# A change to a kernel

A Trainium2 kernel in Tile for eight cores. Each change is traced through the code before it is run; then its result is given, and at the end why.

## The inputs

From the reference program:

~~~python
D_MODEL = 1024
BATCH = 1
SEQ = 512
DEPTH = 2
N_EVEN = (DEPTH + 1) // 2
N_ODD = DEPTH // 2
NORM_EPS = 1e-6
D_FF = 4 * D_MODEL
LRU_WIDTH = D_MODEL // 2
LRU_BLOCKS = 8
LRU_BLOCK = LRU_WIDTH // LRU_BLOCKS
CONV_WIDTH = 4
LRU_C = 8.0
RWKV_WIDTH = D_MODEL // 2
RWKV_HEAD = 64
RWKV_HEADS = RWKV_WIDTH // RWKV_HEAD
DECAY_LORA = 64
AAA_LORA = 64
GATE_LORA = 128
RWKV_LN_EPS = 64e-5
RWKV_COLS = 3 * RWKV_WIDTH + DECAY_LORA + AAA_LORA + GATE_LORA
AB_IN = 2 * LRU_WIDTH + RWKV_COLS
RET_HEADS = 4
RET_QK = D_MODEL
RET_V = 2 * D_MODEL
RET_DK = RET_QK // RET_HEADS
RET_DV = RET_V // RET_HEADS
RET_CHUNK = 128
RET_EPS = 1e-6
ROPE_BASE = 10000.0
RET_IN = 2 * RET_QK + 2 * RET_V
kernel_name = "hybrid_rglru_rwkv7_retention_trunk"
~~~

## The kernel

This version passes the check below. Parts that the changes do not touch are left out, as marked.

~~~python
import numpy as np
import concourse.bass as bass
from concourse import mybir
AF = mybir.ActivationFunctionType
OP = mybir.AluOpType
BF = mybir.dt.bfloat16
F32 = mybir.dt.float32
AX = mybir.AxisListType
RG = [list(range(8))]
ALL = ("core_a", "core_b", "hbm")
try:
    import ml_dtypes
    NPBF = ml_dtypes.bfloat16
except ImportError:
    import jax.numpy as _jnp
    NPBF = _jnp.bfloat16
def input_shard_spec():
    v = (None, ALL)
    return {
        "x": (None, ALL, None),
        "ffn_w_in": (None, None, ALL),
        "ffn_w_out": (None, ALL, None),
# ... lines 23 to 61 left out
def kernel(tc, ins, outs):
    nc = tc.nc
    out = outs[0]
    V, S, G, PE = nc.vector, nc.scalar, nc.gpsimd, nc.tensor
# ... lines 66 to 70 left out
    with tc.sbuf_pool(name="sb", bufs=1) as pool, tc.psum_pool(name="ps", bufs=8) as pp:
# ... lines 72 to 74 left out
        def T(shape, dt=F32, tag=None, bufs=1, main=False):
            cnt[0] += 1
            n = tag or ("t%d" % cnt[0])
            return (pool if main else cur[0]).tile(list(shape), dt, name="%s_%d" % (n, cnt[0]), tag=n, bufs=bufs)
        def P(shape=(128, 512), dt=F32):
            cnt[0] += 1
            return pp.tile(list(shape), dt, name="p%d" % cnt[0], tag="ps")
        pid = nc.sync.partition_id()
        def table(name):
            tc.keep_in_program_order(nc.scalar.preload_act_table_set(name))
        LNEXP, TANH = "natural_log_exp_and_others", "exp_and_others"
        def a2a(dst, src):
            with tc.collective(replica_groups=RG, shared_outs=[dst], sems=1) as co:
                (recv,) = co.sems
                inc = co.remote_dma_broadcast_einops(dst, src, remote_sem=recv, rearrange="R P S F -> S P R F")
                co.wait_inc(recv, inc, acquire=[dst])
        def allgather(*pairs):
            dsts = [d for d, _ in pairs]
            with tc.collective(replica_groups=RG, shared_outs=dsts, sems=len(pairs)) as co:
                incs = [co.remote_dma_broadcast_einops(d, s, remote_sem=sem, repeat="R P F -> S P R F")
                        for (d, s), sem in zip(pairs, co.sems)]
                for d, sem, inc in zip(dsts, co.sems, incs):
                    co.wait_inc(sem, inc, acquire=[d])
        class Exchange:
            def __init__(self, dsts):
                self.dsts = dsts
                self.cm = tc.collective(replica_groups=RG, shared_outs=dsts, sems=len(dsts))
                self.co = self.cm.__enter__()
                self.sems = list(self.co.sems)
                self.inc = {}
            def a2a(self, i, src):
                self.inc[i] = self.co.remote_dma_broadcast_einops(self.dsts[i], src, remote_sem=self.sems[i], rearrange="R P S F -> S P R F")
            def ag(self, i, src):
                self.inc[i] = self.co.remote_dma_broadcast_einops(self.dsts[i], src, remote_sem=self.sems[i], repeat="R P F -> S P R F")
            def wait(self):
                for i, inc in self.inc.items():
                    self.co.wait_inc(self.sems[i], inc, acquire=[self.dsts[i]])
                self.cm.__exit__(None, None, None)
        def flat(ap):
            return ap.rearrange("p k t -> p (k t)")
        def bc(g, n):
            return g.unsqueeze(2).to_broadcast([128, g.shape[1], n])
        def rowb(r, k):
            return r.unsqueeze(1).to_broadcast([128, k, r.shape[1]])
# ... lines 119 to 122 left out
        MUS, MUI, MLS = cst[:, 0:128], cst[:, 128:256], cst[:, 256:384]
        EYE, NEYE, BLK = cst[:, 384:512], cst[:, 512:640], cst[:, 640:768]
        SHUP, SHDN = cst[:, 768:896], cst[:, 896:1024]
        CEN = cst[:, 1024:1152]
# ... lines 127 to 135 left out
        names = ["rwkv_w0", "rwkv_a0", "rwkv_k_k", "rwkv_k_a", "rwkv_r_k", "lru_ba", "lru_bx", "lru_lambda", "lru_conv_b"]
        W0, A0, KK, KA, RK, BA, BX, LAM, CB, CW = range(10)
        MR, MK, MV, MDW, MDG = 13, 14, 15, 16, 17
        g2 = T([128, 64], BF)
        lnwb = T([128, 2, 64], BF)
        def load_w(o, base):
            nc.sync.dma_start(out=abw[:, :, o:o + 64], in_=wsrc[:, :, bass.ds(pid * 64 + base, 64)])
        nc.sync.dma_start(out=xo[:], in_=ins["x"][0, :, :])
        table(LNEXP)
        nc.sync.dma_start(out=EYE, in_=cst_d[:, 384:512])
        nc.sync.dma_start(out=gr0[:], in_=ins["norm_mix_pre"][:, :].rearrange("l (k p) -> (l k) p", p=128))
        nc.sync.dma_start(out=abw[:, :, 320:576], in_=wsrc[:, :, 2560:2816])
# ... lines 148 to 158 left out
        def load_rest():
            for j, base in ((2, 512), (0, 1024), (1, 2048)):
                nc.sync.dma_start(out=abw2[:, :, j, :], in_=wsrc[:, :, bass.ds(pid * 64 + base, 64)])
            nc.sync.dma_start(out=cst[:, 512:1152], in_=cst_d[:, 512:1152])
            nc.sync.dma_start(out=cst[:, 0:384], in_=cst_d[:, 0:384])
            for j, n in enumerate(["norm_mix_post", "norm_ffn_pre", "norm_ffn_post"]):
                nc.sync.dma_start(out=gr[j * 16:(j + 1) * 16, :], in_=ins[n][:, :].rearrange("l (k p) -> (l k) p", p=128))
            nc.sync.dma_start(out=g2[:], in_=ins["rwkv_g2"][0, :, :])
            nc.sync.dma_start(out=lnwb[:, 0, :], in_=ins["rwkv_ln_w"][0:1, :].partition_broadcast(128))
            nc.sync.dma_start(out=lnwb[:, 1, :], in_=ins["rwkv_ln_b"][0:1, :].partition_broadcast(128))
        abo = T([128, 8, 1024], BF, main=True)
        fi, fo = [], []
        for l in range(2):
            a = T([128, 8, 512], BF, main=True)
            b = T([128, 4, 1024], BF, main=True)
            fi.append(a)
            fo.append(b)
        rw = T([128, 8, 4, 256], BF, main=True)
        rot = T([128, 2, 512], BF, main=True)
        dmk = T([128, 3, 256], BF, main=True)
        ro = T([128, 16, 1024], BF, main=True)
        def load_in(l):
            nc.sync.dma_start(out=fi[l][:], in_=ins["ffn_w_in"][l, :, :].rearrange("(k p) c -> p k c", p=128))
        def load_out(l):
            nc.sync.dma_start(out=fo[l][:], in_=ins["ffn_w_out"][l, :, :].rearrange("(k p) c -> p k c", p=128))
        def load_ro(j):
            rosrc = ins["ret_w_out"][0, :, :].rearrange("(k p) c -> p k c", p=128)
            nc.sync.dma_start(out=ro[:, j * 4:(j + 1) * 4, :], in_=rosrc[:, j * 4:(j + 1) * 4, :])
# ... lines 187 to 206 left out
        def warm(n, w=512):
            pw_ = P()
            for i in range(n):
                PE.matmul(pw_[:, 0:w], ones[:], wones[:, 0:w], start=True, stop=True)
# ... lines 211 to 223 left out
        X = Exchange([xa[0][:].rearrange("p r k t -> p r (k t)"), la[:].rearrange("p r a t -> p r (a t)"), xa[1][:].rearrange("p r k t -> p r (k t)")])
# ... lines 225 to 229 left out
        V.tensor_tensor(ss[:, 2:3], ss[:, 0:1], ss[:, 1:2], OP.add)
        act(ss[:, 3:4], ss[:, 2:3], AF.Ln, scale=1.0 / 1024, bias=EPS[0:64])
        act(ss[:, 3:4], ss[:, 3:4], AF.Exp, scale=-0.5)
        dgl = T([64, 64], BF)
        V.tensor_scalar(dgl[:], EYE[0:64, 0:64], ss[:, 3:4], None, OP.mult)
        pxo = P((128, 8, 64), BF)
        for kt in range(8):
            PE.transpose(pxo[:, kt, :], xo[:, kt * 128:(kt + 1) * 128], EYE[0:64, 0:64])
        pg = P((128, 128), BF)
        PE.transpose(pg[:, 0:16], gr0[:], EYE[0:16, 0:16])
        gv = T([128, 4, 2, 8], main=True)
        gvf = gv[:].rearrange("p a l k -> p (a l k)")
# ... lines 242 to 244 left out
        for kt in range(8):
            i, o = ((0, kt) if kt < 4 else (1 + (kt - 4) // 2, kt % 2))
            PE.matmul(px[i][:, o, :], xo[:, kt * 128:(kt + 1) * 128], dgl[:], start=(o == 0), stop=True, skip_group_check=True)
        V.tensor_tensor(xn[:, 0:4, :], px[0][:], bc(gv[:, 0, 0, 0:4], 64), OP.mult)
        X.ag(0, flat(xn[:, 0:4, :]))
        V.tensor_tensor(xn[:, 4:6, :], px[1][:], bc(gv[:, 0, 0, 4:6], 64), OP.mult)
        for kt in (6, 7):
            act(xn[:, kt, :], px[2][:, kt - 6, :], AF.Copy, scale=gv[:, 0, 0, kt:kt + 1])
        warm(4, 128)
        plo = P((128, 2, 64))
        lo = T([128, 2, 64], BF)
        for a_ in range(2):
            for kt in range(8):
                PE.matmul(plo[:, a_, :], abw[:, kt, 320 + a_ * 128:448 + a_ * 128], xn[:, kt, :], start=(a_ == 0 and kt == 0), stop=(kt == 7), skip_group_check=True)
        V.tensor_copy(lo[:], plo[:])
        X.ag(1, lo[:].rearrange("p a t -> p (a t)"))
        X.ag(2, flat(xn[:, 4:8, :]))
        act(h[:], pxo[:], AF.Copy)
        X.wait()
        G.tensor_copy(abw2[0:1, 0, :, 0:1], la[0:1, 0, 0, 0:3].unsqueeze(2))
# ... lines 265 to 267 left out
        for hh in range(2):
# ... lines 269 to 274 left out
        for hh in range(2):
            PE.matmul(pv[hh * 64:hh * 64 + 64, :], vr[:], EYE[0:32, 0:32], start=True, stop=False, skip_group_check=True)
        PE.matmul(pv[:, MDW:MDW + 2], vdg[:], EYE[0:2, 0:2], start=False, stop=True, skip_group_check=True)
        vec = T([128, 32])
        V.tensor_copy(vec[:], pv[:])
        def vc(i):
            return vec[:, i:i + 1]
        om = T([128, 8])
        V.tensor_scalar(om[:, 0:5], vec[:, MR:MR + 5], -1.0, 1.0, OP.mult, OP.add)
        hv = T([128, 8])
        V.tensor_scalar(hv[:], vec[:, 0:8], 0.5, None, OP.mult)
        okh = T([128, 1])
        V.tensor_scalar(okh[:], vc(KA), -0.5, 1.0, OP.mult, OP.add)
        lm = T([128, 4])
        act(lm[:, 0:1], vc(LAM), AF.Abs)
        act(lm[:, 1:2], lm[:, 0:1], AF.Exp, scale=-1.0)
        act(lm[:, 2:3], lm[:, 1:2], AF.Ln, bias=1.0)
        V.tensor_scalar(lm[:, 3:4], vc(LAM), -1.0, 0.0, OP.mult, OP.max)
        cc = T([128, 2])
# ... lines 294 to 298 left out
        def group(col, halo, part=None, ps=None):
            ps = ps or P()
            for kt in (range(8) if part is None else range(part * 4, part * 4 + 4)):
                w = abw2[:, kt, col, :] if col < 3 else abw[:, kt, col:col + 64]
                xk = xa[kt // 4][:, :, kt % 4, :]
                for hh in range(2):
                    PE.matmul(ps[hh * 64:hh * 64 + 64, 3:259].rearrange("p (r t) -> p r t", r=4), w, xk[:, hh * 4:hh * 4 + 4, :],
                              start=(kt == 0), stop=(kt == 7), skip_group_check=True)
                if halo:
                    PE.matmul(ps[64:128, 3 - halo:3], w, xk[:, 3, 64 - halo:64], start=False, stop=(kt == 7), skip_group_check=True)
            if halo and part != 0:
                PE.matmul(ps[0:64, 3 - halo:3], w, z3[:, 0:halo], start=False, stop=True, skip_group_check=True)
            return ps
        def mix(ps, mi, dt=F32):
            t1 = T([128, 256], tag="mixt", bufs=3)
            act(t1[:], ps[:, 3:259], AF.Copy, scale=om[:, mi - MR:mi - MR + 1])
            o = T([128, 256], dt)
            V.scalar_tensor_tensor(o[:], ps[:, 2:258], vc(mi), t1[:], OP.mult, OP.add)
            return o
        def mix_lo(a_, mi, E):
            o = T([128, 8, 64], BF)
            c = la[:, :, a_, :]
            if a_ == 0:
                V.tensor_scalar(o[:], c, om[:, mi - MR:mi - MR + 1], None, OP.mult)
            else:
                act(o[:], c, AF.Copy, scale=om[:, mi - MR:mi - MR + 1])
            E.scalar_tensor_tensor(o[:, :, 1:64], c[:, :, 0:63], vc(mi), o[:, :, 1:64], OP.mult, OP.add)
            E.scalar_tensor_tensor(o[:, 1:8, 0], c[:, 0:7, 63], vc(mi), o[:, 1:8, 0], OP.mult, OP.add)
            return o[:].rearrange("p r t -> p (r t)")
        def half_mm(wi, rhs):
            ps = P()
            for hh in range(2):
                hs = slice(hh * 64, hh * 64 + 64)
                PE.matmul(ps[hs, 0:256], w2[hs, wi, :], rhs[hs, :], start=True, stop=True)
            return ps
        def lora_mm(wi, rows, rhs):
            ps = P()
            for hh in range(2):
                PE.matmul(ps[hh * 64:hh * 64 + 64, 0:256], w2[rows, wi, :], rhs[:, hh * 256:hh * 256 + 256], start=True, stop=True)
            return ps
        def t2(ap):
            return ap.rearrange("p (j t) -> p j t", j=2)
        order.__exit__(None, None, None)
        order = tc.manual_schedule(engines={mybir.EngineType.SP, mybir.EngineType.Activation, mybir.EngineType.PE, mybir.EngineType.DVE})
        order.__enter__()
        def dup(src):
            ps = P((128, 128))
            for hh in range(2):
                PE.matmul(ps[hh * 64:hh * 64 + 64, :], EYE[0:64, 0:64], src[:].rearrange("p a c -> p (a c)"), start=True, stop=True)
            return ps
        w2 = T([128, 4, 64], BF)
        ax_ps = group(192, 3, 0)
        dwa = mix_lo(0, MDW, V)
        tdw = T([64, 512], BF)
        dgt = [T([128, 8, 64], BF) for _ in range(2)]
        cg = la[:, :, 1, :]
        act(dgt[0][:], cg, AF.Copy, scale=om[:, MDG - MR:MDG - MR + 1])
        act(tdw[:], dwa[0:64], AF.Tanh)
        act(dgt[1][:], cg, AF.Copy, scale=vc(MDG))
        G.tensor_tensor(dgt[0][:, :, 1:64], dgt[0][:, :, 1:64], dgt[1][:, :, 0:63], OP.add)
        G.tensor_tensor(dgt[0][:, 1:8, 0], dgt[0][:, 1:8, 0], dgt[1][:, 0:7, 63], OP.add)
        dg = dgt[0][:].rearrange("p r t -> p (r t)")
        pw2 = dup(w2h)
        V.tensor_copy(w2[:, 0:2].rearrange("p a c -> p (a c)"), pw2[:])
        group(192, 3, 1, ax_ps)
        k_ps = group(64, 1, 0)
        pw = lora_mm(0, slice(0, 64), tdw)
        pa = lora_mm(1, slice(64, 128), dwa[64:128])
        lw = T([128, 256])
        act(lw[:], pw[:, 0:256], AF.Tanh, scale=0.5, bias=hv[:, W0:W0 + 1])
        cva = [T([128, 256]) for _ in range(4)]
        def conv(j):
            V.scalar_tensor_tensor(cva[j + 1][:], ax_ps[:, j:j + 256], vc(CW + j), cva[j][:], OP.mult, OP.add)
        V.tensor_scalar(cva[0][:], ax_ps[:, 3:259], vc(CW + 3), vc(CB), OP.mult, OP.add)
        conv(0)
        conv(1)
        group(64, 1, 1, k_ps)
        def mix_copy(ps, mi):
            t1 = T([128, 256], tag="mixt", bufs=3)
            act(t1[:], ps[:, 3:259], AF.Copy, scale=om[:, mi - MR:mi - MR + 1])
            return t1
        def mix_add(ps, mi, t1, dt=F32):
            o = T([128, 256], dt)
            V.scalar_tensor_tensor(o[:], ps[:, 2:258], vc(mi), t1[:], OP.mult, OP.add)
            return o
        k1 = mix_copy(k_ps, MK)
        th = T([128, 256])
        act(th[:], pa[:, 0:256], AF.Tanh, scale=0.5, bias=hv[:, A0:A0 + 1])
        act(dg, dg, AF.Tanh, scale=0.5)
        ce = -0.5 * float(np.exp(-0.5))
        V.tensor_scalar(lw[:], lw[:], ce, ce, OP.mult, OP.add)
        L = T([128, 256])
        V.tensor_tensor_scan(L[:], onesf[:], lw[:], 0.0, OP.mult, OP.add)
        L4 = L[:].rearrange("p (q t) -> p q t", t=64)
        Lm = T([128, 4])
        V.tensor_copy(Lm[:], L4[:, :, 32:33].rearrange("p q o -> p (q o)"))
        Lr = T([128, 256])
        V.tensor_tensor(Lr[:].rearrange("p (q t) -> p q t", t=64), L4, Lm[:].unsqueeze(2).to_broadcast([128, 4, 64]), OP.subtract)
        kp1 = T([128, 256])
        G.tensor_scalar(kp1[:], th[:], hv[:, KA:KA + 1], okh[:], OP.mult, OP.add)
        Lx = T([128, 256])
        G.tensor_tensor(Lx[:], Lr[:], lw[:], OP.subtract)
        conv(2)
        cvb = T([128, 256], BF)
        V.tensor_copy(cvb[:], cva[3][:])
        ag_ps = group(2, 0)
        pw2 = dup(w2x)
        r_ps = group(0, 1)
        v_ps = group(1, 1)
        agx, ag2 = T([128, 256]), T([128, 256])
        act(agx[:], ag_ps[:, 3:259], AF.Copy)
        act(ag2[:], ag_ps[:, 3:259], AF.Square)
        act(w2[:, 2:4].rearrange("p a c -> p (a c)"), pw2[:], AF.Copy)
        r1 = mix_copy(r_ps, MR)
        G.tensor_scalar(ag2[:], ag2[:], 0.044715, 1.0, OP.mult, OP.add)
        G.tensor_tensor(ag2[:], ag2[:], agx[:], OP.mult)
        eP, eN, eX = T([128, 256]), T([128, 256]), T([128, 256])
        act(eN[:], Lr[:], AF.Exp, scale=-1.0)
        act(eP[:], Lr[:], AF.Exp)
        act(eX[:], Lx[:], AF.Exp)
        v1 = mix_copy(v_ps, MV)
        kx = mix_add(k_ps, MK, k1)
        pr = half_mm(2, cvb)
        pi = half_mm(3, cvb)
        Tr, Ti, T2 = T([128, 256]), T([128, 256]), T([128, 256])
        act(Tr[:], pr[:, 0:256], AF.Tanh, scale=0.5, bias=hv[:, BA:BA + 1])
        kk2 = T([128, 256], BF)
        act(kk2[:], kx[:], AF.Square, scale=vc(KK))
        act(T2[:], Tr[:], AF.Tanh, scale=cc[:, 0:1], bias=cc[:, 0:1])
        act(Ti[:], pi[:, 0:256], AF.Tanh, scale=0.5, bias=hv[:, BX:BX + 1])
        pk = P()
        PE.matmul(pk[:, 0:256], BLK, kk2[:], start=True, stop=True)
        rx = mix_add(r_ps, MR, r1)
        bf_ = T([128, 256])
        V.scalar_tensor_tensor(bf_[:], th[:], 1.0, kx[:], OP.add, OP.mult)
        kp = T([128, 256])
        V.tensor_tensor(kp[:], kp1[:], kx[:], OP.mult)
        kt_ = T([128, 256], BF)
        V.tensor_tensor(kt_[:], kp[:], eN[:], OP.mult)
        ZR = T([128, 2, 2, 128], BF)
        V.tensor_tensor(ZR[:, :, 1, :], t2(rx[:]), t2(eP[:]), OP.mult)
        V.scalar_tensor_tensor(bf_[:], bf_[:], hv[:, KK:KK + 1], eN[:], OP.mult, OP.mult)
        agt = T([128, 256])
        act(agt[:], ag2[:], AF.Tanh, scale=0.7978845608028654)
        table(LNEXP)
        kn = T([128, 256])
        V.tensor_scalar(kn[:], pk[:, 0:256], 1e-24, None, OP.max)
        act(kn[:], kn[:], AF.Ln, scale=float(2.0 ** 30))
        act(kn[:], kn[:], AF.Exp, scale=-0.5, bias=C15)
        sdg = T([128, 512], BF)
        G.tensor_scalar(sdg[:], dg, 0.5, 0.5, OP.mult, OP.add)
        zf = T([128, 256])
        V.scalar_tensor_tensor(zf[:], kx[:], vc(KK), eX[:], OP.mult, OP.mult)
        vx = mix_add(v_ps, MV, v1, BF)
        pg = P((128, 128), BF)
        PE.transpose(pg[:, 0:48], gr[:], EYE[0:48, 0:48])
        V.tensor_copy(gvf[:, 16:64], pg[:, 0:48])
        rkb = T([128, 256], BF)
        V.scalar_tensor_tensor(rkb[:], rx[:], vc(RK), kp[:], OP.mult, OP.mult)
        iu = T([128, 256])
        V.scalar_tensor_tensor(iu[:], Ti[:], 1.0, cva[3][:], OP.add, OP.mult)
        gel = T([128, 256])
        V.scalar_tensor_tensor(gel[:], agt[:], 1.0, agx[:], OP.add, OP.mult)
        bt = T([128, 256], BF)
        V.tensor_tensor(bt[:], bf_[:], kn[:], OP.mult)
        V.tensor_tensor(ZR[:, :, 0, :], t2(zf[:]), t2(kn[:]), OP.mult)
        la, lb = T([128, 256]), T([128, 256])
        pt = P((128, 3, 2, 128), BF)
        def tok_t(n, src):
            for j in range(2):
                PE.transpose(pt[:, n, j, :], src[:, j * 128:(j + 1) * 128], EYE)
        warm(10, 128)
        psv = P((128, 2, 128))
        for j in range(2):
            PE.matmul(psv[:, j, :], vx[:, j * 128:(j + 1) * 128], CEN, start=True, stop=True)
        tok = T([128, 4, 2, 2, 64], BF)
        act(tok[:, 3].rearrange("p b c d -> p b (c d)"), psv[:], AF.Copy)
        tok_t(0, vx)
        tok_t(2, kt_)
        warm(12, 128)
        MLB = MLS.unsqueeze(1).to_broadcast([128, 2, 128])
        BT = T([128, 2, 2, 2, 128], BF)
        KT = T([128, 2, 2, 2, 128], BF)
        A0_ = T([128, 2, 2, 128], BF)
        psB, psK, psA = [P((128, 2, 2, 128)) for _ in range(2)], [P((128, 2, 2, 128)) for _ in range(2)], [P((128, 2, 128)) for _ in range(2)]
        def pair_mm(dst, lhs, rhs):
            for j in range(2):
                for hh in range(2):
                    hs = slice(hh * 64, hh * 64 + 64)
                    js = slice(j * 128, j * 128 + 128)
                    PE.matmul(dst[hh][:, j], lhs(hs, js, j), rhs(hs, js, j), start=True, stop=True)
        pair_mm(psB, lambda hs, js, j: bt[hs, js], lambda hs, js, j: ZR[hs, j, :, :])
        pair_mm(psA, lambda hs, js, j: ZR[hs, j, 0, :], lambda hs, js, j: bt[hs, js])
        pair_mm(psK, lambda hs, js, j: kt_[hs, js], lambda hs, js, j: ZR[hs, j, :, :])
        tok_t(1, bt)
        MUB = MUS.unsqueeze(1).to_broadcast([128, 2, 128])
        MIB = MUI.unsqueeze(1).to_broadcast([128, 2, 128])
        for hh in range(2):
            V.tensor_tensor(BT[:, hh, :, 0, :], psB[hh][:, :, 0, :], MUB, OP.mult)
            V.tensor_tensor(A0_[:, hh], psA[hh][:], MLB, OP.mult)
        for hh in range(2):
            V.tensor_tensor(KT[:, hh, :, 0, :], psK[hh][:, :, 0, :], MUB, OP.mult)
        raw = T([128, 2, 2, 2, 128], BF)
        for hh in range(2):
            act(raw[:, 0, hh], psB[hh][:, :, 1, :], AF.Copy)
        for hh in range(2):
            V.tensor_copy(raw[:, 1, hh], psK[hh][:, :, 1, :])
        psX = [P((128, 2, 128)) for _ in range(2)]
        X = [T([128, 2, 128], BF, tag="X%d" % hh, bufs=2) for hh in range(2)]
        A = {(hh, j): (BT[:, hh, j, 0, :], A0_[:, hh, j]) for hh in range(2) for j in range(2)}
        levels = [A]
        def square(p, order_, engines):
            if len(levels) < p + 2:
                levels.append({})
            for hh, j in order_:
                at, an = levels[p][hh, j]
                pn = P((128, 2, 128))
                n = 2 if p < 4 else 1
                PE.matmul(pn[:, 0, :], an, at, start=True, stop=True)
                if n == 2:
                    PE.matmul(pn[:, 1, :], at, an, start=True, stop=True)
                t = T([128, 2, 128], BF, tag="pow%d%d" % (hh, j), bufs=3)
                if engines[hh, j]:
                    act(t[:, 0:n], pn[:, 0:n], AF.Copy)
                else:
                    V.tensor_copy(t[:, 0:n], pn[:, 0:n])
                levels[p + 1][hh, j] = (t[:, 0, :], t[:, 1, :])
        def evac_x(hh, on_act=True):
            t = T([128, 2, 128], BF, tag="X%d" % hh, bufs=2)
            if on_act:
                act(t[:], psX[hh][:], AF.Copy)
            else:
                V.tensor_copy(t[:], psX[hh][:])
            X[hh] = t
        def apply(p):
            for hh in range(2):
                for j in range(2):
                    PE.matmul(psX[hh][:, j, :], levels[p][hh, j][0], X[hh][:, j], start=False, stop=True, skip_group_check=True)
        X = [None, None]
        HJ = [(0, 0), (0, 1), (1, 0), (1, 1)]
        HJ2 = [(0, 1), (0, 0), (1, 1), (1, 0)]
        on_hh = {k: k[0] == 0 for k in HJ}
        on_j = {k: k[1] == 0 for k in HJ}
        for hh in range(2):
            hs = slice(hh * 64, hh * 64 + 64)
            for j in range(2):
                PE.matmul(psX[hh][:, j, 0:64], ZR[hs, j, 0, :], NEYE[hs, hh * 64:hh * 64 + 64], start=(j == 0), stop=True, skip_group_check=True)
        square(0, HJ, on_j)
        warm(4, 128)
        for hh in range(2):
            for j in range(2):
                PE.matmul(psX[hh][:, j, 64:128], KT[:, hh, j, 0, :], tok[:, 3, j, hh, :], start=False, stop=True, skip_group_check=True)
        act(la[:], T2[:], AF.Ln, scale=2.0, bias=TINY)
        act(lb[:], T2[:], AF.Ln, bias=1.0)
        G.tensor_tensor(la[:], la[:], lb[:], OP.subtract)
        square(1, HJ[0:2], on_j)
        evac_x(0)
        square(1, HJ[2:4], on_j)
        evac_x(1)
        V.tensor_copy(tok[:, 0:3].rearrange("p a b c d -> p (a b c d)"), pt[:].rearrange("p a b c -> p (a b c)"))
        G.tensor_tensor(BT[:, 0, :, 1, :], raw[:, 0, 0], MIB, OP.mult)
        G.tensor_tensor(BT[:, 1, :, 1, :], raw[:, 0, 1], MIB, OP.mult)
        apply(0)
        psg = P((128, 2, 2, 64))
        for hh in range(2):
            for j in range(2):
                PE.matmul(psg[:, hh, j, :], sdg[:, hh * 256 + j * 128:hh * 256 + (j + 1) * 128], g2[:], start=True, stop=True)
        evac_x(0)
        evac_x(1)
        psb = P((128, 2, 2))
        for j in range(2):
            PE.matmul(psb[:, j, :], rkb[:, j * 128:(j + 1) * 128], BLK[:, 0:128:64], start=True, stop=True)
        square(2, HJ2, on_j)
        bon = T([128, 2, 2])
        V.tensor_copy(bon[:], psb[:])
        bv = T([128, 2, 2, 64])
        G.tensor_tensor(bv[:], tok[:, 0].rearrange("p j h c -> p h j c"),
                        bon[:].rearrange("p j h -> p h j").unsqueeze(3).to_broadcast([128, 2, 2, 64]), OP.mult)
        G.tensor_tensor(bv[:].rearrange("p h j c -> p (h j) c"), bv[:].rearrange("p h j c -> p (h j) c"),
                        lnwb[:, 1, :].unsqueeze(1).to_broadcast([128, 4, 64]), OP.add)
        act(la[:], la[:], AF.Exp, scale=0.5, bias=LQ)
        aL = T([128, 256])
        act(aL[:], Tr[:], AF.Exp, scale=cc[:, 1:2], bias=cc[:, 1:2])
        dr = T([128, 256])
        G.tensor_tensor(dr[:], la[:], iu[:], OP.mult)
        D = T([128, 4])
        dd = T([128, 4])
        V.tensor_tensor(dd[:, 1:4], Lm[:, 1:4], Lm[:, 0:3], OP.subtract)
        le = T([128, 2], F32)
        V.tensor_tensor(le[:, 0:1], L[:, 255:256], Lm[:, 3:4], OP.subtract)
        leh = T([128, 2], BF)
        V.tensor_copy(leh[:, 0:1], le[:, 0:1])
        V.tensor_tensor(le[:, 1:2], le[:, 0:1], leh[:, 0:1], OP.subtract)
        V.tensor_copy(leh[:, 1:2], le[:, 1:2])
        apply(1)
        warm(6, 128)
        G.tensor_tensor(KT[:, 0, :, 1, :], raw[:, 1, 0], MIB, OP.mult)
        G.tensor_tensor(KT[:, 1, :, 1, :], raw[:, 1, 1], MIB, OP.mult)
        evac_x(0)
        evac_x(1, False)
        pl = P()
        PE.matmul(pl[:, 0:1], SHUP, leh[:, 0:1], start=True, stop=False)
        PE.matmul(pl[:, 0:1], SHUP, leh[:, 1:2], start=False, stop=True)
        square(3, HJ2, on_j)
        V.tensor_tensor(dd[:, 0:1], pl[:, 0:1], Lm[:, 0:1], OP.add)
        act(D[:], dd[:], AF.Exp)
# ... lines 605 to 609 left out
        evac_x(1)
        square(4, HJ2, on_j)
        hl = T([128, 256])
        V.tensor_tensor_scan(hl[0:64, :], aL[0:64, :], dr[0:64, :], 0.0, OP.mult, OP.add)
# ... lines 614 to 627 left out
        def chunk(c):
            ch = c % 2
            return c // 4, (c // 2) % 2, ch, slice(ch * 64, ch * 64 + 64), slice((c // 4) * 64, (c // 4) * 64 + 64)
        def pre_n(c):
            hh, j, ch, ts_, sh = chunk(c)
            d = c + 1
            new = (ch, d // 4) not in fresh
            fresh.add((ch, d // 4))
            PE.matmul(psN[ch][chunk(d)[4], d % 4, :], tok[ts_, 2, j, hh, :], tok[ts_, 3, j, hh, :], start=new, stop=False, skip_group_check=True)
        def pre_m(c):
            hh, j, ch, ts_, sh = chunk(c)
            PE.matmul(psM[ch][sh, c % 4, :], EYE[ts_, ts_], EYE[ts_, ts_], start=(c in (1, 2, 4, 5)), stop=False, skip_group_check=True)
        def pre_y(hh, j):
            PE.matmul(psY[hh, j], KT[:, hh, j, 1, :], tok[:, 3, j, hh, :], start=(hh, j) != (0, 1), stop=False, skip_group_check=True)
        evac_x(0)
        evac_x(1)
# ... lines 644 to 661 left out
        def jc(ap):
            return ap.rearrange("p j (c t) -> p j c t", c=2)
        G.tensor_tensor(jc(rD[:]), jc(ZR[:, :, 1, :]), D[:].rearrange("p (j c) -> p j c", c=2).unsqueeze(3).to_broadcast([128, 2, 2, 64]), OP.mult)
        for c in range(1, 7):
            pre_m(c)
# ... lines 667 to 671 left out
        MT = T([128, 4, 64], BF)
        St = T([128, 4, 64], BF)
        def map_n(c):
            hh, j, ch, ts_, sh = chunk(c)
            d = c + 1
            PE.matmul(psN[ch][chunk(d)[4], d % 4, :], tok[ts_, 1, j, hh, :], X[hh][ts_, j, 64:128], start=False, stop=(c == 0), skip_group_check=True)
        def map_m(c):
            hh, j, ch, ts_, sh = chunk(c)
            PE.matmul(psM[ch][sh, c % 4, :], X[hh][ts_, j, 0:64], tok[ts_, 1, j, hh, :], start=False, stop=True, skip_group_check=True)
        def mt(*cs):
            for c in cs:
                hh, j, ch, ts_, sh = chunk(c)
                V.tensor_scalar(MT[sh, c % 4, :], psM[ch][sh, c % 4, :], D[sh, c % 4:c % 4 + 1], None, OP.mult)
        def step(c):
            hh, j, ch, ts_, sh = chunk(c)
            dh, d = chunk(c + 1)[4], c + 1
            if c > 0:
                PE.matmul(psN[ch][dh, d % 4, :], MT[sh, c % 4, :], St[sh, c % 4, :], start=False, stop=True, skip_group_check=True)
            act(St[dh, d % 4, :], psN[ch][dh, d % 4, :], AF.Copy)
        psE = P((128, 2, 128))
        ET = T([128, 2, 128], BF)
        def e_mm():
            for j in range(2):
                for hh in range(2):
                    hs = slice(hh * 64, hh * 64 + 64)
                    PE.matmul(psE[hs, j, :], X[hh][:, j, 0:64], BT[:, hh, j, 1, :], start=True, stop=True)
        def e_out():
            for q in (1, 2, 3, 0):
                ts_ = slice((q % 2) * 64, (q % 2) * 64 + 64)
                V.scalar_tensor_tensor(ET[:, q // 2, ts_], psE[:, q // 2, ts_], D[:, q:q + 1], rD[:, q // 2, ts_], OP.mult, OP.add)
        def y_mm(hh, j):
            PE.matmul(psY[hh, j], BT[:, hh, j, 1, :], X[hh][:, j, 64:128], start=False, stop=True, skip_group_check=True)
        def state_y(c):
            hh, j, ch, ts_, hs = chunk(c)
            PE.matmul(psY[hh, j][ts_, :], ET[hs, j, ts_], St[hs, c % 4, :], start=False, stop=True, skip_group_check=True)
        yv = T([128, 2, 2])
        ysq = T([128, 2, 2, 64])
        yt = T([128, 2, 2, 64], BF)
        def fin_sq(hh, j):
            act(ysq[:, hh, j, :], psY[hh, j], AF.Square, accum_out=yv[:, hh, j:j + 1])
        def fin_n(hh, j0, j1):
            act(yv[:, hh, j0:j1], yv[:, hh, j0:j1], AF.Ln, scale=1.0 / 64, bias=LNEPS)
            act(yv[:, hh, j0:j1], yv[:, hh, j0:j1], AF.Exp, scale=-0.5)
            for j in range(j0, j1):
                V.scalar_tensor_tensor(yt[:, hh, j, :], psY[hh, j], yv[:, hh, j:j + 1], gw[:, hh, j, :], OP.mult, OP.mult)
        def gb_mm(ps, hh, js):
            for i, j in enumerate(js):
                PE.matmul(ps[64:128, i * 128:(i + 1) * 128], gb[:, hh, j, :], EYE, start=(i == 0), stop=False, skip_group_check=True)
        def fin_t(ps, hh, js):
            n = len(js) * 128
            for i, j in enumerate(js):
                PE.matmul(ps[64:128, i * 128:(i + 1) * 128], yt[:, hh, j, :], EYE, start=False, stop=True, skip_group_check=True)
            c0 = hh * 256 + js[0] * 128
            V.tensor_copy(p0f[64:128, c0:c0 + n], ps[64:128, 0:n])
# ... lines 726 to 772 left out
        fin_sq(1, 0)
        act(p0f[0:64, 256:512], psh[0:64, 0:256], AF.Copy)
        gb_mm(pyt[2], 1, (1,))
        warm(3, 128)
# ... lines 777 to 784 left out
        HV = [slice(0, 4), slice(4, 8)]
        HT = [slice(0, 32), slice(32, 64)]
        def hg_old(g):
            o = T([128, 8, 64], F32, tag="hgo", bufs=1)
            G.tensor_tensor(o[:], h[:], bc(g, 64), OP.mult)
            return o
        def rstd(ps, w, sl=None):
            r = T([128, w], F32, tag="r%d" % w, bufs=2)
            act(r[:], ps, AF.Ln, scale=1.0 / 1024, bias=EPS)
            act(r[:], r[:], AF.Exp, scale=-0.5)
            return r
        def post_send(pm, gpost, l, hgo, hgt=None):
# ... lines 797 to 808 left out
            for q in range(2):
# ... lines 810 to 812 left out
                d = T([128, 8, 8, 32], BF, tag="hT%d" % q, bufs=2)
                hT.append(d)
                pairs.append((d[:].rearrange("p r k t -> p r (k t)"), flat(hg[:])))
            allgather(*pairs)
            for q in range(2):
                t = T([128, 4, 64], F32, tag="pt", bufs=2)
                V.tensor_tensor(t[:], pm[q][:], bc(gpost[:, HV[q]], 64), OP.mult)
                V.tensor_tensor(t[:], t[:], rowb(r[:], 4), OP.mult)
                V.tensor_tensor(h[:, HV[q], :], h[:, HV[q], :], t[:], OP.add)
            return hT
        def to_rows(a):
            pf = P((128, 256))
            for k in range(8):
                PE.matmul(pf[(k // 2) * 32:(k // 2) * 32 + 32, (k % 2) * 128:(k % 2) * 128 + 128], a[:, k, :], EYE,
                          start=(k % 2 == 0), stop=True, skip_group_check=True, tile_position=(0, (k // 2) * 32))
            return pf
        class FFN:
            def __init__(self, l, hT):
                self.l, self.hT = l, hT
                self.hid = [T([128, 4, 256], BF, tag="hid%d" % q) for q in range(2)]
                self.pm = [None, None]
                self.rc = [[], []]
            def inp(self, q, mts, late=False):
                for mt in mts:
                    pb = P((128, 256))
                    for kt in range(8):
                        PE.matmul(pb[:].rearrange("p (r t) -> p r t", r=8), fi[self.l][:, kt, mt * 128:(mt + 1) * 128], self.hT[q][:, :, kt, :],
                                  start=(kt == 0), stop=(kt == 7))
                    rl = T([128, 256], BF, tag="rl", bufs=2)
                    act(rl[:], pb[:], AF.Relu)
                    if late:
                        return lambda: V.tensor_tensor(self.hid[q][:, mt, :], rl[:], rl[:], OP.mult)
                    V.tensor_tensor(self.hid[q][:, mt, :], rl[:], rl[:], OP.mult)
            def squares(self):
                self.hsq = [T([128, 4, 64], BF, tag="sq%d" % q, bufs=2) for q in range(2)]
                for q in range(2):
                    act(self.hsq[q][:], h[:, HV[q], :], AF.Square)
            def epsrow(self):
                ps = P((128, 64))
                for q in range(2):
                    for k in range(4):
                        PE.matmul(ps[:], ones[:], self.hsq[q][:, k, :], start=(q == 0 and k == 0), stop=(q == 1 and k == 3))
                ex = T([1, 64], F32, tag="ex", bufs=2)
                V.tensor_scalar(ex[:], ps[0:1, :], 1.0 / 1024, 1e-6, OP.mult, OP.add)
                V.scalar_tensor_tensor(ex[:], ex[:], 1024e-6, ex[:], OP.mult, OP.mult)
                self.ex = T([1, 2, 64], BF, tag="exs", bufs=2)
                V.tensor_copy(self.ex[:, 0, :], ex[:])
                V.tensor_tensor(self.ex[:, 1, :], ex[:], self.ex[:, 0, :], OP.subtract)
            def out(self, q, pairs, sends=None):
                l, hid = self.l, self.hid[q]
                for pr_ in pairs:
# ... lines 864 to 866 left out
                    for kt in range(4):
                        for c in range(2):
                            ct = pr_ * 2 + c
                            PE.matmul(po[:, c, :], fo[l][:, kt, ct * 128:(ct + 1) * 128], hid[:, kt, :],
                                      start=(kt == 0 and c == 0), stop=(kt == 3), skip_group_check=True)
                    src = po[:].rearrange("p c (s t) -> p c s t", s=8)
                    dst = self.pay[:, :, (pr_ % 2) * 2:(pr_ % 2) * 2 + 2, :].rearrange("p s c t -> p c s t")
                    if pr_ % 2 == 0:
                        act(dst, src, AF.Copy)
                    else:
                        V.tensor_copy(dst, src)
                        src = self.pay[:].rearrange("p s c t -> p s (c t)")
                        if sends is None:
                            rc = T([128, 8, 4, 32], BF, tag="rcv%d%d" % (q, pr_ // 2))
                            a2a(rc[:].rearrange("p r c t -> p r (c t)"), src)
                            self.rc[q].append(rc)
                        else:
                            sends(pr_ // 2, src)
            def exchange(self, *extra):
                self.rc[1] = [T([128, 8, 4, 32], BF, tag="rcv1%d" % i) for i in range(2)]
                return Exchange([rc[:].rearrange("p r c t -> p r (c t)") for rc in self.rc[1]] + list(extra))
            def sum(self, q):
                pm = P((128, 8, 32))
                for i, rc in enumerate(self.rc[q]):
                    for rr in range(8):
                        PE.matmul(pm[:, HV[i], :], EYE, rc[:, rr, :, :], start=(i == 0 and rr == 0), stop=(rr == 7), skip_group_check=True)
                self.pm[q] = pm
            def reduce(self, q, i):
                if i == 0:
                    self.pm[q] = T([128, 8, 32], F32, tag="pmr", bufs=1)
                V.tensor_reduce(self.pm[q][:, HV[i], :].rearrange("p c t -> p (c t)"),
                                self.rc[q][i][:].rearrange("p r c t -> p (c t) r"), axis=AX.X, op=OP.add)
            def sq1_res(self, q, gpost, gnext):
                gg = T([128, 8], F32, tag="gg", bufs=2)
                V.tensor_tensor(gg[:], gpost, gnext, OP.mult)
                self.s1 = T([128, 8, 32], BF, tag="s1", bufs=2)
                act(self.s1[:], self.pm[q][:], AF.Square)
                self.tg = T([128, 8, 32], F32, tag="ptg", bufs=1)
                V.tensor_tensor(self.tg[:], self.pm[q][:], bc(gg[:], 32), OP.mult)
                self.t = T([128, 8, 32], F32, tag="pt", bufs=2)
                V.tensor_tensor(self.t[:], self.pm[q][:], bc(gpost, 32), OP.mult)
            def res_send(self, q, r, old):
                hg = T([128, 8, 32], BF, tag="hg%d" % q, bufs=2)
                V.tensor_tensor(self.tg[:], self.tg[:], rowb(r[:], 8), OP.mult)
                V.tensor_tensor(hg[:], self.tg[:], old[:, :, HT[q]], OP.add)
                return hg
            def res(self, q, r):
                V.tensor_tensor(self.t[:], self.t[:], rowb(r[:], 8), OP.mult)
                V.tensor_tensor(h[:, :, HT[q]], h[:, :, HT[q]], self.t[:], OP.add)
                s2 = T([128, 8, 32], BF, tag="s1", bufs=2)
                act(s2[:], h[:, :, HT[q]], AF.Square)
                return s2
            def sq1_rows(self, q, gpost):
                self.s1 = T([128, 8, 32], BF, tag="s1", bufs=2)
                act(self.s1[:], self.pm[q][:], AF.Square)
                self.t = T([128, 8, 32], BF, tag="ptb", bufs=2)
                V.tensor_tensor(self.t[:], self.pm[q][:], bc(gpost, 32), OP.mult)
            def rows(self, q, hrow):
                ps = self.ms(q)
                pt = to_rows(self.t[:])
                r = T([128, 1], F32, tag="rw1", bufs=2)
                jk = T([128, 32], F32, tag="jkr", bufs=2)
                V.scalar_tensor_tensor(jk[:], ps[:], 1.0, eye4[:], OP.mult, OP.mult, accum_out=r[:])
                act(r[:], r[:], AF.Ln, scale=1.0 / 1024)
                act(r[:], r[:], AF.Exp, scale=-0.5)
                of = T([128, 256], BF, tag="of%d" % q)
                V.scalar_tensor_tensor(of[:], pt[:], r[:], hrow[:], OP.mult, OP.add)
                return of
            def rms(self, q):
                ps = self.ms(q)
                r = T([128, 32], F32, tag="r32", bufs=2)
                act(r[:], ps[:], AF.Ln, scale=1.0 / 1024)
                act(r[:], r[:], AF.Exp, scale=-0.5)
                return r
            def ms(self, q):
                ps = P((128, 32))
                for i in range(2):
                    PE.matmul(ps[:], ones[0:1, :], self.ex[:, i, HT[q]], start=(i == 0), stop=False)
                for k in range(8):
                    PE.matmul(ps[:], ones[:], self.s1[:, k, :], start=False, stop=(k == 7))
                return ps
        def ret_r(s2):
            ps = P((128, 32))
            for k in range(8):
                PE.matmul(ps[:], ones[:], s2[:, k, :], start=(k == 0), stop=(k == 7))
            return rstd(ps[:], 32)
        def recv_h(q):
            return T([128, 8, 8, 32], BF, tag="hT%d" % q, bufs=2)
        def rkt(d):
            return d[:].rearrange("p r k t -> p r (k t)")
# ... lines 957 to 967 left out
        for ct in range(8):
            for r in range(8):
                PE.matmul(pm0[ct // 4][:, ct % 4, :], abo[:, r, ct * 128:(ct + 1) * 128], rc0[:, r, :], start=(ct % 4 == 0 and r == 0), stop=(r == 7), skip_group_check=True)
        V.tensor_copy(fi[1][0:1, 0, 0:1], rc0[0:1, 0, 0:1])
        load_in(1)
# ... lines 973 to 976 left out
        F = FFN(0, hT)
# ... lines 978 to 997 left out
        X = F.exchange(rkt(hT1[0]), rr[0][:])
# ... lines 999 to 1008 left out
        def feat(w, q, pm=None, ts=(0, 1)):
            pm = pm or P((128, 2, 256))
            for t in ts:
                for kt in range(8):
                    PE.matmul(pm[:, t, :].rearrange("p (r t) -> p r t", r=8), rw[:, kt, w, t * 128:(t + 1) * 128], hT1[q][:, :, kt, :],
                              start=(kt == 0 and t == 0), stop=(kt == 7), skip_group_check=True)
            return pm
        cr = [T([128, 2, 256], BF) for _ in range(2)]
        rcol = [T([128, 2]) for _ in range(2)]
        def norms(q):
            G.tensor_tensor(cr[q][:], rot[:, :, q * 256:q * 256 + 256], rowb(rr[q][:].rearrange("p r t -> p (r t)"), 2), OP.mult)
        def cols(q):
            for g in range(2):
                jk = T([128, 128], BF, tag="jk", bufs=1)
                V.scalar_tensor_tensor(jk[:], rr[q][:, g * 4:g * 4 + 4, :].rearrange("p r t -> p (r t)"), 1.0, EYE, OP.mult, OP.mult, accum_out=rcol[q][:, g:g + 1])
        def rot_copy(pm):
            s = T([128, 2, 256], BF, tag="rs", bufs=2)
            act(s[:], pm[:], AF.Copy)
            return s
        def rotary(s, q, o):
            rotary2(rotary1(s, q), q, o)
        def rotary1(s, q):
            cs = slice(q * 256, q * 256 + 256)
            cosb, sinb = cr[q][:, 0, :], cr[q][:, 1, :]
            mc = T([128, 2, 256], BF, tag="rmc", bufs=1)
            ms = T([128, 2, 256], BF, tag="rms", bufs=1)
            V.tensor_tensor(mc[:], s[:], rowb(cosb, 2), OP.mult)
            V.tensor_tensor(ms[:], s[:], rowb(sinb, 2), OP.mult)
            return mc, ms
        def rotary2(mcs, q, o):
            cs = slice(q * 256, q * 256 + 256)
            mc, ms = mcs
            V.tensor_tensor(o[:, 0, cs], mc[:, 0, :], ms[:, 1, :], OP.subtract)
            V.tensor_tensor(o[:, 1, cs], mc[:, 1, :], ms[:, 0, :], OP.add)
        def vfeat(q, pv_, g):
            for kt in range(8):
                for u in range(4):
                    PE.matmul(pv_[u * 32:u * 32 + 32, g, :], hT1[q][:, g * 4 + u, kt, :], rw[:, kt, 2, :], start=(kt == 0), stop=(kt == 7),
                              skip_group_check=True, tile_position=(0, u * 32))
        def gate(pm, q):
            cs = slice(q * 256, q * 256 + 256)
            gn = T([128, 2, 256], F32, tag="gn", bufs=1)
            V.tensor_tensor(gn[:], pm[:], rowb(rr[q][:].rearrange("p r t -> p (r t)"), 2), OP.mult)
            tg = T([128, 2, 256], F32, tag="tg", bufs=1)
            act(tg[:], gn[:], AF.Tanh, scale=0.5)
            V.scalar_tensor_tensor(sg[:, :, cs], tg[:], 1.0, gn[:], OP.add, OP.mult)
        def vcopy(q, pv_):
            for g in range(2):
                act(vt[:, q, g], pv_[:, g, :], AF.Copy, scale=rcol[q][:, g:g + 1])
        norms(0)
        F.reduce(1, 0)
# ... lines 1060 to 1069 left out
        X = Exchange([rkt(hT1[1]), rr[1][:]])
# ... lines 1071 to 1102 left out
        def own(ap, g):
            return ap.rearrange("p (h o) -> p h o", h=2)[:, :, g * 128:(g + 1) * 128]
        blocks = [(0, 0), (1, 0), (0, 1), (1, 1)]
        st = T([128, 4, 512], BF)
        for b, (hj, gj) in enumerate(blocks):
            pss = P()
            js = slice(hj * 256 + gj * 128, hj * 256 + gj * 128 + 128)
            n = 512 if gj == 0 else 256
            for t in range(2):
# ... lines 1112 to 1117 left out
        pst = [P((128, 256)) for _ in range(2)]
        def hv(ap):
            return ap.rearrange("p (h o) -> p h o", h=2)
        def grp(ap, g):
            return ap.rearrange("p (h r t) -> p r h t", h=2, r=8)[:, g * 4:g * 4 + 4]
        def y_out(g):
            for t in range(2):
                act(own(ysqb[:, t, :], g), hv(pys[g][t][:]), AF.Square)
                V.tensor_tensor(pay1[:, g * 4:g * 4 + 4, t], pys[g][t][:].rearrange("p (h r t) -> p r h t", h=2, r=4), grp(sg[:, t, :], g), OP.mult)
        for b, (hj, gj) in enumerate(blocks):
            for g in range(gj, 2):
                rhs = own(st[:, b, :], g) if gj == 0 else hv(st[:, b, 0:256])
                for t in range(2):
                    PE.matmul(hv(pys[g][t][:]), vt[:, hj, gj, t * 128:(t + 1) * 128], rhs, start=(b == 0), stop=(b == 1 + 2 * g))
                if b == 1 and g == 0:
                    y_out(0)
        y_out(1)
        for g in range(2):
            for t in range(2):
                PE.matmul(pst[g][:].rearrange("p (h o) -> p h o", h=2), ones[:], own(ysqb[:, t, :], g), start=(t == 0), stop=(t == 1), skip_group_check=True)
            act(pay1[:, g * 4:g * 4 + 4, 2], pst[g][:].rearrange("p (h r t) -> p r h t", h=2, r=4), AF.Copy)
        rc1 = T([128, 8, 3, 64], BF)
        a2a(rc1[:].rearrange("p r d t -> p r (d t)"), pay1[:].rearrange("p s d h t -> p s (d h t)"))
# ... lines 1141 to 1144 left out
        for hp in range(2):
            hs = slice(hp * 2, hp * 2 + 2)
            V.tensor_tensor(rs[:, hs], rc1h[:, hs, 0, 2, :], rc1h[:, hs, 1, 2, :], OP.add)
            act(rs[:, hs], rs[:, hs], AF.Ln, scale=1.0 / 512, bias=EPS)
            act(rs[:, hs], rs[:, hs], AF.Exp, scale=-0.5, bias=LH)
        for hp in range(2):
            hs = slice(hp * 2, hp * 2 + 2)
            for u in range(2):
                V.tensor_tensor(yn[:, hs, u], rc1h[:, hs, u, 0:2, :], rs[:, hs, :].unsqueeze(2).to_broadcast([128, 2, 2, 64]), OP.mult)
        pm1 = [P((128, 4, 64)) for _ in range(2)]
        for ks_ in ([0, 1, 4, 5], [2, 3, 6, 7], range(8, 16)):
            for ct in range(8):
                for kt in ks_:
                    PE.matmul(pm1[ct // 4][:, ct % 4, :], ro[:, kt, ct * 128:(ct + 1) * 128], yn[:, kt // 4, (kt // 2) % 2, kt % 2, :],
                              start=(kt == 0 and ct % 4 == 0), stop=(kt == 15), skip_group_check=True)
        hT = post_send(pm1, gv[:, 1, 1, :], 1, hgo)
        warm(10)
        F = FFN(1, hT)
# ... lines 1163 to 1176 left out
        def h_rows(q):
            ph = to_rows(hb[:, :, HT[q]])
            o = T([128, 256], F32, tag="hr%d" % q)
            act(o[:], ph[:], AF.Copy)
            return o
        outv = out[0].rearrange("(r h t) (k c) -> h k t r c", h=2, t=32, k=4)
        og = [T([128, 8, 256], BF, tag="og%d" % q) for q in range(2)]
        def store(q, ks_):
            for k in ks_:
                nc.sync.dma_start(out=outv[q, k], in_=og[q][k * 32:k * 32 + 32, :, :])
        X = F.exchange(og[0][0:64], og[0][64:128])
# ... lines 1188 to 1200 left out
        Y = Exchange([og[1][0:64], og[1][64:128]])
# ... lines 1202 to 1208 left out
~~~

## The check

Each version is built for the chip and then run in the instruction-level simulator with its race detector on. The run must end, and the outputs must be finite and agree with the reference within bounds. A version can fail by a data race, a semaphore race, a deadlock, NaN or inf, wrong values, a read of memory that it has not written, or a refusal by the build. The simulator fills memory that was never written with NaN and refuses most reads of bytes that still belong to an earlier tile. Tile gives a tile its slot at its first write; tiles of one tag take their slots in the order in which the code first writes them, while other ready work may be reordered; a deadlock over slots is found when the kernel is built.

## Change 1, to the kernel above

~~~diff
--- before.py
+++ after.py
@@ -403,12 +403,18 @@
         V.tensor_copy(cvb[:], cva[3][:])
         ag_ps = group(2, 0)
         pw2 = dup(w2x)
+        act(w2[:, 2:4].rearrange("p a c -> p (a c)"), pw2[:], AF.Copy)
         r_ps = group(0, 1)
+        pri = P()
+        for i in range(2):
+            for hh in range(2):
+                hs = slice(hh * 64, hh * 64 + 64)
+                PE.matmul(pri[hs, i * 256:i * 256 + 256], w2[hs, 2 + i, :], cvb[hs, :], start=(i == 0), stop=True, skip_group_check=True)
+        pr, pi = pri[:, 0:256], pri[:, 256:512]
         v_ps = group(1, 1)
         agx, ag2 = T([128, 256]), T([128, 256])
         act(agx[:], ag_ps[:, 3:259], AF.Copy)
         act(ag2[:], ag_ps[:, 3:259], AF.Square)
-        act(w2[:, 2:4].rearrange("p a c -> p (a c)"), pw2[:], AF.Copy)
         r1 = mix_copy(r_ps, MR)
         G.tensor_scalar(ag2[:], ag2[:], 0.044715, 1.0, OP.mult, OP.add)
         G.tensor_tensor(ag2[:], ag2[:], agx[:], OP.mult)
@@ -418,14 +424,12 @@
         act(eX[:], Lx[:], AF.Exp)
         v1 = mix_copy(v_ps, MV)
         kx = mix_add(k_ps, MK, k1)
-        pr = half_mm(2, cvb)
-        pi = half_mm(3, cvb)
         Tr, Ti, T2 = T([128, 256]), T([128, 256]), T([128, 256])
-        act(Tr[:], pr[:, 0:256], AF.Tanh, scale=0.5, bias=hv[:, BA:BA + 1])
+        act(Tr[:], pr, AF.Tanh, scale=0.5, bias=hv[:, BA:BA + 1])
         kk2 = T([128, 256], BF)
         act(kk2[:], kx[:], AF.Square, scale=vc(KK))
         act(T2[:], Tr[:], AF.Tanh, scale=cc[:, 0:1], bias=cc[:, 0:1])
-        act(Ti[:], pi[:, 0:256], AF.Tanh, scale=0.5, bias=hv[:, BX:BX + 1])
+        act(Ti[:], pi, AF.Tanh, scale=0.5, bias=hv[:, BX:BX + 1])
         pk = P()
         PE.matmul(pk[:, 0:256], BLK, kk2[:], start=True, stop=True)
         rx = mix_add(r_ps, MR, r1)
@@ -459,14 +463,11 @@
         V.scalar_tensor_tensor(iu[:], Ti[:], 1.0, cva[3][:], OP.add, OP.mult)
         gel = T([128, 256])
         V.scalar_tensor_tensor(gel[:], agt[:], 1.0, agx[:], OP.add, OP.mult)
-        bt = T([128, 256], BF)
-        V.tensor_tensor(bt[:], bf_[:], kn[:], OP.mult)
-        V.tensor_tensor(ZR[:, :, 0, :], t2(zf[:]), t2(kn[:]), OP.mult)
         la, lb = T([128, 256]), T([128, 256])
-        pt = P((128, 3, 2, 128), BF)
+        pt = [P((128, 2, 2, 128), BF)]
         def tok_t(n, src):
             for j in range(2):
-                PE.transpose(pt[:, n, j, :], src[:, j * 128:(j + 1) * 128], EYE)
+                PE.transpose(pt[-1][:, n, j, :], src[:, j * 128:(j + 1) * 128], EYE)
         warm(10, 128)
         psv = P((128, 2, 128))
         for j in range(2):
@@ -474,7 +475,11 @@
         tok = T([128, 4, 2, 2, 64], BF)
         act(tok[:, 3].rearrange("p b c d -> p b (c d)"), psv[:], AF.Copy)
         tok_t(0, vx)
-        tok_t(2, kt_)
+        tok_t(1, kt_)
+        V.tensor_copy(tok[:, 0:3:2].rearrange("p a b c d -> p a (b c d)"), pt[0][:].rearrange("p a b c -> p a (b c)"))
+        bt = T([128, 256], BF)
+        V.tensor_tensor(bt[:], bf_[:], kn[:], OP.mult)
+        V.tensor_tensor(ZR[:, :, 0, :], t2(zf[:]), t2(kn[:]), OP.mult)
         warm(12, 128)
         MLB = MLS.unsqueeze(1).to_broadcast([128, 2, 128])
         BT = T([128, 2, 2, 2, 128], BF)
@@ -490,19 +495,14 @@
         pair_mm(psB, lambda hs, js, j: bt[hs, js], lambda hs, js, j: ZR[hs, j, :, :])
         pair_mm(psA, lambda hs, js, j: ZR[hs, j, 0, :], lambda hs, js, j: bt[hs, js])
         pair_mm(psK, lambda hs, js, j: kt_[hs, js], lambda hs, js, j: ZR[hs, j, :, :])
-        tok_t(1, bt)
         MUB = MUS.unsqueeze(1).to_broadcast([128, 2, 128])
         MIB = MUI.unsqueeze(1).to_broadcast([128, 2, 128])
         for hh in range(2):
             V.tensor_tensor(BT[:, hh, :, 0, :], psB[hh][:, :, 0, :], MUB, OP.mult)
             V.tensor_tensor(A0_[:, hh], psA[hh][:], MLB, OP.mult)
-        for hh in range(2):
-            V.tensor_tensor(KT[:, hh, :, 0, :], psK[hh][:, :, 0, :], MUB, OP.mult)
         raw = T([128, 2, 2, 2, 128], BF)
         for hh in range(2):
             act(raw[:, 0, hh], psB[hh][:, :, 1, :], AF.Copy)
-        for hh in range(2):
-            V.tensor_copy(raw[:, 1, hh], psK[hh][:, :, 1, :])
         psX = [P((128, 2, 128)) for _ in range(2)]
         X = [T([128, 2, 128], BF, tag="X%d" % hh, bufs=2) for hh in range(2)]
         A = {(hh, j): (BT[:, hh, j, 0, :], A0_[:, hh, j]) for hh in range(2) for j in range(2)}
@@ -543,7 +543,12 @@
             hs = slice(hh * 64, hh * 64 + 64)
             for j in range(2):
                 PE.matmul(psX[hh][:, j, 0:64], ZR[hs, j, 0, :], NEYE[hs, hh * 64:hh * 64 + 64], start=(j == 0), stop=True, skip_group_check=True)
-        square(0, HJ, on_j)
+        square(0, HJ[0:2], on_j)
+        V.tensor_tensor(KT[:, 0, :, 0, :], psK[0][:, :, 0, :], MUB, OP.mult)
+        square(0, HJ[2:4], on_j)
+        V.tensor_tensor(KT[:, 1, :, 0, :], psK[1][:, :, 0, :], MUB, OP.mult)
+        for hh in range(2):
+            V.tensor_copy(raw[:, 1, hh], psK[hh][:, :, 1, :])
         warm(4, 128)
         for hh in range(2):
             for j in range(2):
@@ -555,7 +560,9 @@
         evac_x(0)
         square(1, HJ[2:4], on_j)
         evac_x(1)
-        V.tensor_copy(tok[:, 0:3].rearrange("p a b c d -> p (a b c d)"), pt[:].rearrange("p a b c -> p (a b c)"))
+        pt.append(P((128, 1, 2, 128), BF))
+        tok_t(0, bt)
+        V.tensor_copy(tok[:, 1].rearrange("p b c d -> p (b c d)"), pt[1][:, 0].rearrange("p b c -> p (b c)"))
         G.tensor_tensor(BT[:, 0, :, 1, :], raw[:, 0, 0], MIB, OP.mult)
         G.tensor_tensor(BT[:, 1, :, 1, :], raw[:, 0, 1], MIB, OP.mult)
         apply(0)
~~~

### Trace

1. The hunks, in order.
 - Hunk 1: the Act copy of `w2[:, 2:4]` moves ahead of `r_ps`. A new one-bank tile `pri` takes four matmuls between `r_ps` and `v_ps`.
 - Hunk 2: `pr = half_mm(2, cvb)` and `pi = half_mm(3, cvb)` go. `Tr` and `Ti` read the halves of `pri`.
 - Hunk 3: `bt` and the `ZR[:, :, 0, :]` write leave this place. `pt` becomes a list holding a (128,2,2,128) bf16 tile.
 - Hunk 4: `kt_` goes to index 1. A DVE copy writes `tok[:, 0:3:2]`, then `bt` and `ZR` are written.
 - Hunk 5: `tok_t(1, bt)`, the `KT` products and the `raw[:, 1]` copies leave.
 - Hunk 6: `square(0)` is split, with the `KT` products between and after its halves, and the `raw[:, 1]` copies behind.
 - Hunk 7: a second tile `pt[1]` is appended, takes `bt`, and is copied to `tok[:, 1]`.

2. Hunk 1, bytes and shapes. `pri = P()` is [128,512] fp32, 2048 bytes, exactly one bank. The loop runs:
 - i=0 hh=0: partitions 0-63, columns 0-255, weights `w2[0:64, 2, :]`, `cvb[0:64]`, start True.
 - i=0 hh=1: partitions 64-127, columns 0-255, start True.
 - i=1 hh=0: partitions 0-63, columns 256-511, weights `w2[0:64, 3, :]`, start False.
 - i=1 hh=1: partitions 64-127, columns 256-511, start False.

 Each result is 64 by 256, what `half_mm` gave with `wi` 2 and 3. `pr, pi = pri[:, 0:256], pri[:, 256:512]` therefore names the right columns.

3. Do the start=False matmuls add onto stale data? The PSUM page of the Trainium skill says that a first matmul clears the written-bits over the whole 2 KiB bank on the quadrants it writes, and that a later one without the flag overwrites where the bit is clear. The hh=0 start covers quadrants 0 and 1, the hh=1 start quadrants 2 and 3. A matmul sets bits only on its own columns, so columns 256-511 are still clear when i=1 arrives: they are overwritten. The hh=1 start clears nothing in quadrants 0 and 1, and no partial sum is open there. The values hold.

4. Do the hh=0 and hh=1 matmuls collide in the bank? They use rows 0-63 and 64-127, which are different row tiles. The same page quotes a vendor guide that says row tiles may not access one bank together. Its measured error is for one bank and one quadrant, and it reports that accesses to different quadrants of a bank run clean, for pairs of different engines. Here hh=0 writes only quadrants 0-1 and hh=1 only 2-3. i=0 hh=0 and i=1 hh=0 share row and column tile and start and finish in program order. `half_mm` pairs its writes to one bank in this shape too. The vendor sentence, read strictly, leaves a little doubt; the measured condition is not met.

5. Could Act read `pr` while PE still writes `pi`? `act(Tr[:], pr, ...)` is traced after all four matmuls. Tile serializes any two engines on one bank of a tensor, so Act waits for i=1 also.

6. Are the inputs of `pri` ready, without a cycle? PE needs `w2[:, 2:4]` from `act(w2[:, 2:4]..., pw2[:], AF.Copy)` and `cvb` from `V.tensor_copy(cvb[:], cva[3][:])`. Both are traced before the matmuls. Act reaches the copy after the Tanh of `dg`, whose input comes from GpSimd sums of earlier Act writes; `pw2` comes from `dup(w2x)`, in front of `r_ps` on PE. DVE reaches `cvb` after `conv(2)` and the scan, whose sources are `ax_ps`, `pw` and Act results, all from earlier PE work. Nothing upstream waits on `pri`. How `w2x` is loaded is left out; its reader `dup` did not move.

7. Slots around hunk 1. Live when `v_ps` is first written: `k_ps` (until `kx`), `ag_ps`, `pw2`, `r_ps` (until `rx`), `pri`, `v_ps`, six of eight. Two `half_mm` tiles became one, so the demand falls.

8. Hunks 3 and 4, indices. `vx` to `pt[0]` index 0, `kt_` to index 1. `tok[:, 0:3:2]` selects indices 0 and 2 as [128,2,256]; `pt[0][:].rearrange("p a b c -> p a (b c)")` is [128,2,256]. So `tok` 0 gets `vx` and `tok` 2 gets `kt_`, as the three-part tile gave. `tok[:, 3]` is not touched. The tile is 1024 bytes in a bank; the transposes write bf16 runs of 128, an even count, unit step. VectorE may read bf16 from PSUM.

9. Moved `bt` and `ZR`: does any reader come first? `bt` is read by `pair_mm(psB...)`, `pair_mm(psA...)` and the later `tok_t`; `ZR[:, :, 0, :]` by the same `pair_mm` calls, by `pair_mm(psK...)` and by the `psX` matmuls. All follow. The sources `bf_`, `kn` and `zf` have tags of their own. On DVE the `tok` copy now stands ahead of `bt`: it waits for PE transposes of `vx` and `kt_`, both earlier on DVE, and for `warm(10)` and `psv`, which need no `bt`. No cycle closes.

10. Slots through hunk 5. First writes: `psv`, `pt[0]`, the `warm(12)` tile, `psB` x2, `psA` x2, `psK` x2, `psX` x2. The ninth, `psK[1]`, needs a release; `psv` frees after the Act write of `tok[:, 3]`. `psX[0]` and `psX[1]` can use `pt[0]` (DVE copy, ahead of `bt`) and the warm tile, which has no reader.

11. Hunk 6, now that `psK` lives longer: can PE starve? At `square(0, ...)` the held tiles are `psX` x2 and `psK` x2, leaving four. `psB` is freed by the `BT` products and `act(raw[:, 0, hh], ...)`, `psA` by the `A0_` products, all ahead of the squares. The four `pn` tiles fit: total eight. The `warm(4)` tile is a ninth and waits for any evacuation: `pn` (0,0) by Act, (0,1) by DVE. DVE order is evacuation (0,1), `KT` 0, evacuation (1,1), `KT` 1, `raw` copies; each needs only PE work ahead of `warm(4)`. It drains.

12. Readers of the moved writes. `KT[:, hh, :, 0, :]` is read by the `psX` matmul after `warm(4)`, behind both products. `raw[:, 1]` is read by GpSimd after `apply(1)`. `square` appends to `levels` once, so the second half fills the same dictionary; all four entries exist before `square(1, ...)`. Each `KT` product has one PSUM input.

13. Hunk 7. `pt.append(...)` precedes `tok_t(0, bt)`, and `pt[-1]` is looked up at the call, so `bt` lands in `pt[1]` index 0. The copy is [128,256] to `tok[:, 1]`. Slots: `psX` x2, up to four `pn` of `square(1)`, the warm tile and `pt[1]` make eight, and the `pn` tiles drain. Printed readers of `tok[:, 1]` (`map_n`, `map_m`) come later; `bv` reads `tok[:, 0]`, written long before. Whether left-out lines use `pt` by name is not visible.

14. Weighing. The riskiest new access is the shared bank `pri`; `start=(i == 0)` gives one clear per quadrant pair on disjoint columns, and the tracing order of `act(Tr[:], pr, ...)` behind all four matmuls settles the reads. The slot counts stay at or under eight with releases that precede the waiters. No fault was found on the printed lines, so the forecast is that the version should pass.

Verdict before the run: it passes the check (chance of passing: 88 in 100).

### Result

The version passed the check.

## Why change 1 passed

A near version read memory that it had not written, or went out of bounds:

~~~text
concourse.bass_interp.WorkerFailure: Worker process crashed during simulation: 1 (exit code 1), 2 (exit code 1), 3 (exit code 1), 4 (exit code 1), 5 (exit code 1), 6 (exit code 1), 7 (exit code 1), 8 (exit code 1)
Worker 1 raised RuntimeError: Attempt to read data for psum tensor p112_577 (id: 23) accessed memory that's potentially conflicting with
- p44_236 (line 81, id: 8)
- p77_433 (line 81, id: 16)
~~~

From that version to this one:

~~~diff
--- before.py
+++ after.py
@@ -464,7 +464,4 @@
         gel = T([128, 256])
         V.scalar_tensor_tensor(gel[:], agt[:], 1.0, agx[:], OP.add, OP.mult)
-        bt = T([128, 256], BF)
-        V.tensor_tensor(bt[:], bf_[:], kn[:], OP.mult)
-        V.tensor_tensor(ZR[:, :, 0, :], t2(zf[:]), t2(kn[:]), OP.mult)
         la, lb = T([128, 256]), T([128, 256])
         pt = [P((128, 2, 2, 128), BF)]
@@ -478,7 +475,10 @@
         tok = T([128, 4, 2, 2, 64], BF)
         act(tok[:, 3].rearrange("p b c d -> p b (c d)"), psv[:], AF.Copy)
-        V.tensor_copy(tok[:, 0:3:2].rearrange("p a b c d -> p a (b c d)"), pt[0][:].rearrange("p a b c -> p a (b c)"))
         tok_t(0, vx)
         tok_t(1, kt_)
+        V.tensor_copy(tok[:, 0:3:2].rearrange("p a b c d -> p a (b c d)"), pt[0][:].rearrange("p a b c -> p a (b c)"))
+        bt = T([128, 256], BF)
+        V.tensor_tensor(bt[:], bf_[:], kn[:], OP.mult)
+        V.tensor_tensor(ZR[:, :, 0, :], t2(zf[:]), t2(kn[:]), OP.mult)
         warm(12, 128)
         MLB = MLS.unsqueeze(1).to_broadcast([128, 2, 128])
~~~

The riskiest spot is the early evacuation of `pt[0]`. In this version `tok_t(0, vx)` and `tok_t(1, kt_)` come before `V.tensor_copy(tok[:, 0:3:2]..., pt[0][:]...)`, so the copy reads a tile that four transposes have filled: two runs of 128 at index 0 and two at index 1, the whole (128, 2, 2, 128) tile. `tok[:, 0:3:2]` then puts `vx` at 0 and `kt_` at 2.

The near version has the same copy in front of both `tok_t` calls. Tile derives dependencies from the order in which accesses are traced, so nothing made that copy wait for the transposes. It read a PSUM tile with no write before it, whose bytes still belonged to earlier tiles of tag "ps". That matches the message: a read of a psum tensor conflicting with two earlier ones. The message gives no instruction, but `pt[0]` is the only PSUM tile that the differing lines touch, and the copy is the read of it that changed sides, so `p112_577` is `pt[0]`. The numbering agrees: `T` and `P` share one counter, and with `pt[0]` at 112, number 77 is `ag_ps`, an earlier tile of the same tag.

The near version also had `bt` and the `ZR[:, :, 0, :]` write earlier. That is only DVE order: both precede `pair_mm` in either version.

The shared bank `pri` is in neither hunk of that difference. It holds because `start=(i == 0)` clears each quadrant pair once, columns 256-511 are overwritten with their bits clear, and both Tanh reads follow all four matmuls.

The trace in hindsight. The forecast was right. Step 8 checked the copy's shapes and indices, and step 9 placed the copy behind the transposes of `vx` and `kt_`; neither stated that this order is what gives the copy written bytes, and step 14 named `pri` as riskiest instead. Step 4 holds: it separates hh=0 from hh=1 by quadrant, and its sentence on i=0 and i=1 of hh=0 covers one pair that does share quadrants; i=0 and i=1 of hh=1 are alike. Step 7 counts one tile too many: the `pri` matmuls read `w2[:, 2:4]`, so the Act copy that frees `pw2` is done before `v_ps` is first written, and at most five tiles of its list are live, not six; the error is on the safe side. The other counts hold on recount: `pri` is 2048 bytes and the `square(0)` slots are eight. The pass settles the deadlock doubts of steps 10, 11 and 13 for the build and step 13's left-out use of `pt`. Step 4's doubt about row tiles on the chip stays open, not run.

To carry over. When an evacuation copy out of a rotating PSUM tile is moved earlier, check that every matmul or transpose filling the bytes it reads is still written before it in the code, since Tile orders only by what it traced first.
